# A change to a kernel

A Trainium2 kernel in raw Bass. Each change is traced through the code before it is run; then its result is given, and at the end why.

## The inputs

From the reference program:

~~~python
D_MODEL = 1024
BATCH = 1
SEQ = 256
DEPTH = 1
MIX_WIDTH = D_MODEL
MLA_WIDTH = MIX_WIDTH // 2
RET_WIDTH = MIX_WIDTH - MLA_WIDTH
MLA_HEADS = 4
MLA_NOPE_DIM = 128
MLA_ROPE_DIM = 64
MLA_QK_DIM = MLA_NOPE_DIM + MLA_ROPE_DIM
MLA_V_DIM = MLA_WIDTH // MLA_HEADS
MLA_Q_RANK = 256
MLA_KV_RANK = 128
Q_BLOCK = 128
RET_HEADS = 4
RET_HEAD_DIM = RET_WIDTH // RET_HEADS
RET_CHUNK = 128
MEM_TOKENS = 256
CROSS_HEADS = 4
CROSS_HEAD_DIM = D_MODEL // CROSS_HEADS
N_GROUPS = 4
EXPERTS_PER_GROUP = 8
N_EXPERTS = N_GROUPS * EXPERTS_PER_GROUP
TOP_K = 2
EXPERT_FF = 256
ROPE_BASE = 10000.0
EPS = 1e-6
NEG_INF = -1e30
IN_SPLITS = (MLA_Q_RANK, MLA_KV_RANK, MLA_ROPE_DIM, RET_WIDTH, RET_WIDTH, RET_WIDTH, RET_WIDTH)
IN_COLS = sum(IN_SPLITS)
D_RNN = D_MODEL
RG_HEADS = 4
RG_BLOCK = D_RNN // RG_HEADS
RG_C = 8.0
CONV4_WIDTH = 4
D_CONV = D_MODEL
CONV3_WIDTH = 3
D_FF = ((8 * D_MODEL + 3 * 256 - 1) // (3 * 256)) * 256
PLE_DIM = 256
W_IN = sum(IN_SPLITS_2)
def setup_inputs(seed=0):
    out = dict(first_inputs(seed))
    for name, value in second_inputs(seed + 1).items():
        if name != "x":
            out[name + "_2"] = value
    return out
def setup_inputs(seed=0):
    import zlib
    import numpy as np
    out = dict(_drawn_inputs(seed))
    spreads = {}
    factors = {'mla_q_norm_g': 7.698,
     'mla_kv_norm_g': 8.0,
     'mla_q_qk_g': 8.0,
     'mla_k_qk_g': 8.0,
     'ret_gn_g': 12.741,
     'cross_norm_g': 8.0,
     'mem_norm_g': 4.609,
     'cross_q_qk_g': 4.7,
     'cross_k_qk_g': 5.085,
     'b_rg_r_2': 200.0,
     'b_rg_i_2': 200.0,
     'g_ple_2': 200.0,
     'moe_norm_g': 8.0,
     'router_b_group': 8.0,
     'router_b_expert': 8.0,
     'g_mix_2': 8.0,
     'conv4_b_2': 64.0,
     'w_rg_r_2': 64.0,
     'w_rg_i_2': 38.0,
     'lru_lambda_2': 50.064,
     'g_ffn_2': 47.667,
     'p_2': 8.0,
     'conv4_w_2': 8.0,
     'w_ple_gate_2': 8.0,
     'w_ple_2': 8.0}
    for name, (base, spread) in spreads.items():
        noise = np.random.default_rng([zlib.crc32(name.encode()), seed]).standard_normal(out[name].shape)
        drawn = base * np.exp(spread * noise) if base else spread * noise
        out[name] = __import__('jax').numpy.asarray(drawn.astype(out[name].dtype))
    for name, factor in factors.items():
        out[name] = (out[name] * factor).astype(out[name].dtype)
    return out
~~~

## The kernel

This version passes the check below. Parts that the changes do not touch are left out, as marked.

~~~python
from contextlib import ExitStack
import numpy as np
import concourse.bass as bass
from concourse import mybir
F32 = mybir.dt.float32
F32R = mybir.dt.float32r
I32 = mybir.dt.int32
ALU = mybir.AluOpType
ACT = mybir.ActivationFunctionType
AX = mybir.AxisListType.X
P = 128
D = 1024
# ... lines 13 to 15 left out
SLOT = 2048
RING = 3
HEADS = 4
NOPE, ROPE, QK = 128, 64, 192
CROSS = 256
GROUPS, PER_GROUP = 4, 8
EXPERTS = GROUPS * PER_GROUP
# ... lines 23 to 59 left out
def program(nc, a, out, ctx):
    def sb(name, shape, dt=F32):
        return ctx.enter_context(nc.sbuf_tensor(name, shape, dt))
    sems = {}
    def sem(name):
        if name not in sems:
            sems[name] = ctx.enter_context(nc.semaphore(name))
        return sems[name]
    bank = [ctx.enter_context(nc.psum_tensor(f"bank{b}", [P, 512], F32)) for b in range(8)]
    stage = sb("stage", [P, RING, SLOT])
    w_hi = sb("w_hi", [P, RING, SLOT], F32R)
# ... lines 71 to 76 stand in the diff
    aT_lo = sb("aT_lo", [P, 2, 2 * P], F32R)
    cT_hi = sb("cT_hi", [P, 3, 2 * P], F32R)
    cT_lo = sb("cT_lo", [P, 3, 2 * P], F32R)
# ... lines 80 to 95 left out
    r_bias = sb("r_bias", [P, GROUPS + EXPERTS])
    CHOICES = GROUPS + EXPERTS
# ... lines 98 to 112 left out
    head_sums, head_inv, head_rstd = (sb(n, [P, 16]) for n in ("head_sums", "head_inv", "head_rstd"))
# ... lines 114 to 118 left out
    logits = sb("logits", [P, T, GROUPS + EXPERTS])
    diffs = sb("diffs", [P, T, GROUPS + PER_GROUP])
    exps = sb("exps", [P, T, GROUPS + PER_GROUP])
    route = sb("route", [P, 9, T * EXPERTS])
    lam_t = sb("lam_t", [P, 6, KD])
    half = sb("half", [P, 1])
# ... lines 125 to 131 left out
    arena = attention_memory.enter_context(nc.sbuf_tensor("arena", [P, arena_words], F32))
# ... lines 133 to 164 left out
    qk_r = [xs[:, :, 256 * w:256 * w + 256].rearrange("p t (h d) -> p t h d", h=HEADS) for w in (0, 1)]
    attention_memory.close()
    recurrent_memory = ExitStack()
    def rb(name, shape, dt=F32):
        return recurrent_memory.enter_context(nc.sbuf_tensor(name, shape, dt))
# ... lines 170 to 180 left out
    def eb(name, shape, dt=F32):
        return expert_memory.enter_context(nc.sbuf_tensor(name, shape, dt))
# ... lines 183 to 193 left out
    slot_gates = eb("slot_gates", [P, EXPERTS])
# ... lines 195 to 201 left out
    before = []
# ... lines 203 to 219 left out
    U_MOE = len(before)
    U_HEADS = U_MOE + 3 * EXPERTS
# ... lines 222 to 234 left out
        last += [columns(a["w_ple_gate_2"][0], 512 * c, 512, h) for h in range(2)]
    def cols_of(u):
# ... lines 237 to 246 stand in the diff
            self.hi_ready, self.lo_ready = sem(prefix + "w_hi_ready"), sem(prefix + "w_lo_ready")
            self.half_ready, self.unit_done = sem(prefix + "w_half_ready"), sem(prefix + "unit_done")
# ... lines 249 to 277 stand in the diff
                + ["cq", "ckv", "rq0", "rq1", "rk0", "rk1", "rs0", "rs1", "rs2", "ro0", "ro1"]
                + [f"{w}{n}" for w in ("qn", "qr", "kn", "kr") for n in (0, 1)]
# ... lines 280 to 282 left out
                + [f"catc{n}" for n in range(4)] + [f"moe{n}" for n in range(4)] + ["router", "logits", "rank"]
# ... lines 284 to 295 left out
    def product(eng, name):
        b, g = where[name]
        eng.wait_ge(filled[b - 4], g + 1)
        return bank[b]
# ... lines 300 to 312 left out
    small_loads += [
# ... lines 314 to 323 left out
        (r_bias[:, GROUPS:], a["router_b_expert"].to_broadcast([P, EXPERTS])),
# ... lines 325 to 327 left out
    for n, g in enumerate(("mla_q_qk_g", "mla_k_qk_g")):
        small_loads.append((nope_g[:, n:n + 1], a[g][0, 0:NOPE].rearrange("(p k) -> p k", k=1)))
        small_loads.append((rope_g[:, n], a[g][:, NOPE:QK].to_broadcast([P, ROPE])))
# ... lines 331 to 345 left out
    NORMS = ("mem", "attn", "crossq", "moe", "mix", "ffn", "ple", "final")
    TURNED = ("mem", "attn", "cat", "crossq", "catc", "moe", "mix", "ffn", "ple")
    def high_ready(eng, name, n):
        eng.wait_ge(sem("xT_hi"), 4 * TURNED.index(name) + n)
    def copy_half(eng, name, j, dst, scale):
        b = product(eng, name)
        return nc.scalar.activation(dst, b[:, 256 * j:256 * j + 256], ACT.Copy, scale=scale)
# ... lines 353 to 379 left out
    def routing(dve, then):
        tt, ts, stt = nc.vector.tensor_tensor, nc.vector.tensor_scalar, nc.vector.scalar_tensor_tensor
# ... lines 382 to 389 left out
        def first_of_largest(dst, src, best, n, signal=None):
# ... lines 391 to 409 left out
        then(tt(diffs[:, :, 0:GROUPS], g_logit, over(best, GROUPS), ALU.subtract))
        then(tt(biased, g_logit, r_bias[:, 0:GROUPS].unsqueeze(1).to_broadcast([P, T, GROUPS]), ALU.add))
        first_of_largest(group_hot, biased, best, GROUPS, "group_chosen")
        frees(nc.vector.tensor_copy(rank[:].rearrange("p t g -> p (t g)"), product(dve, "rank")[:, 0:(T + 1) * GROUPS]), "rank")
# ... lines 414 to 423 left out
        tt(diffs[:, :, GROUPS:], mine, over(best, PER_GROUP), ALU.subtract).then_inc(sem("route_diffs"), 1)
# ... lines 425 to 457 left out
    def _(sp):
        for t in range(T):
            sp.dma_start(xs[:, t], a["mem"][0, P * t:P * t + P]).then_inc(sem(f"mem_loaded{t}"), 16)
        load_unit(sp, *before[0], 0)
        load_unit(sp, *before[1], 1)
# ... lines 463 to 485 stand in the diff
            sp.wait_ge(lo_ready, U_HEADS)
            def of_group(w):
                return lambda e: w(first_expert + e)
            swiglu_loads(of_group(gate_w), of_group(up_w), of_group(down_w), 0, PER_GROUP, over)
            sp.wait_ge(over.lo_ready, PER_TURN)
        w_in2 = a["w_in_2"][0].rearrange("(p k) n -> p k n", k=KD)
        rg = [a[w][0].rearrange("h (k p) n -> h p k n", k=2) for w in ("w_rg_r_2", "w_rg_i_2")]
        with sp.Fori(0, HEADS) as h:
            for j, group in enumerate(HEAD_GROUPS):
                if group is None:
                    src = rg[j != RG_R][bass.ds(h, 1)].rearrange("h p k n -> p (h k) n")
                    load_unit(sp, src, 512, U_HEADS + j, UNITS_HEAD, h)
                else:
                    load_unit(sp, w_in2[:, :, bass.ds(h * 256 + group * D, 256)], 2048, U_HEADS + j, UNITS_HEAD, h)
        for n, unit in enumerate(middle):
            load_unit(sp, *unit, U_OUT2 + n)
        gu2 = a["w_gate_up_2"][0].rearrange("(p k) n -> p k n", k=KD)
        down2 = a["w_down_2"][0].rearrange("(c p k) n -> c p (k n)", k=2, p=P)
        swiglu_loads(lambda c: gu2[:, :, bass.ds(c * FF, FF)], lambda c: gu2[:, :, bass.ds(c * FF + D_FF, FF)],
                     lambda c: down2[bass.ds(c, 1)].rearrange("c p n -> p (c n)"), U_FFN, STEPS_FFN)
        for n, unit in enumerate(last):
            load_unit(sp, *unit, U_PLE + n)
        for n in range(4):
            t, at = n // 2, slice(512 * (n % 2), 512 * (n % 2) + 512)
            sp.wait_ge(sem("result"), n + 1)
            sp.dma_start(out[0].rearrange("(t p) d -> p t d", p=P)[:, t, at], embed[:, t, at]).then_inc(sem("stored"), 16)
        sp.wait_ge(sem("stored"), 16 * 4)
    @block.gpsimd
    def _(pool):
        nc.gpsimd.memset(eps_col[:], 1.0)
        nc.gpsimd.memset(half[:], 0.5).then_inc(sem("half_set"), 1)
        pool.wait_ge(sem("mem_loaded1"), 16)
        for dst, src in small_loads:
# ... lines 519 to 525 left out
    def _(act):
        for dst, src in first_loads:
# ... lines 528 to 538 left out
        def root(dst, src, inverse_ready, n=1):
            act.wait_ge(sem(inverse_ready), n)
            return nc.scalar.activation(dst, src, ACT.Sqrt)
# ... lines 542 to 547 left out
        def roots(name):
            n = NORMS.index(name) + 1
            root(rstd[:], inverse[:], "norm_inverse", n).then_inc(sem("norm_rstd"), 1)
            act.wait_ge(sem("norm_rstd"), n)
# ... lines 552 to 555 left out
        def high_parts(name, gain):
            for n in range(4):
                b = product(act, f"{name}{n}")
                if gain is None:
                    ins = nc.scalar.activation(xT_hi[:, 2 * n:2 * n + 2].rearrange("p k t -> p (k t)"), b[:, :], ACT.Copy)
                else:
                    for j in range(2):
                        k = 2 * n + j
                        ins = nc.scalar.activation(xT_hi[:, k], b[:, 256 * j:256 * j + 256], ACT.Copy, scale=norm_g[:, gain, k:k + 1])
                ins.then_inc(sem("xT_hi"), 1)
        def norm(src, ready, name, gain):
            squares(src, xs, ready)
            high_parts(name, gain)
            roots(name)
        def head_squares(src_of, n, width, name, junk):
            for m in range(n):
                to = junk[:, width * (m % 8):width * (m % 8) + width]
# ... lines 573 to 579 stand in the diff
            src = b[0:rows, 0:n]
            if len(dst.shape) == 3:
                src = src.rearrange("p (k n) -> p k n", k=dst.shape[1])
            return nc.scalar.activation(dst, src, ACT.Copy, **kw)
        act.wait_ge(sem("half_set"), 1)
        warm_up(ACT.Sqrt)
        squares(xs, k_cross, [("mem_loaded0", 16)])
# ... lines 587 to 591 left out
        def tables():
# ... lines 593 to 602 left out
            nc.scalar.activation(r_hi[:], r_w[:], ACT.Copy).then_inc(sem("router_hi"), 1)
        for c in range(2):
            splits_to(2 * c + 4)
            act.wait_ge(unit_done, 2 * c + 2)
            for t in range(T):
                ins = nc.scalar.activation(k_cross[:, t, 512 * c:512 * c + 512], pair(C_K + c)[t][:, :], ACT.Copy,
                                           scale=rstd[:, t:t + 1])
            ins.then_inc(chunk_freed[(C_K + c) % 2], 1)
# ... lines 611 to 617 stand in the diff
            for t in range(T):
                ins = nc.scalar.activation(v_cross[:, t, 512 * c:512 * c + 512], pair(C_V + c)[t][:, :], ACT.Copy,
                                           scale=rstd[:, t:t + 1])
            ins.then_inc(chunk_freed[(C_V + c) % 2], 1)
            if c == 0:
# ... lines 623 to 627 left out
                squares(x, xs, [("x_loaded", 16)])
# ... lines 629 to 634 left out
        for t in range(T):
            ins = nc.scalar.activation(latent[:, t], pair(C_LAT)[t][:, 0:448], ACT.Copy, scale=rstd[:, t:t + 1])
# ... lines 637 to 644 left out
        root(lat_rstd[:], lat_inv[:], "lat_inverse").then_inc(sem("lat_rstd"), 1)
        def wide_copy(c, u, dst, name=None):
            act.wait_ge(unit_done, u + 1)
            for t in range(T):
                ins = nc.scalar.activation(dst[:, t], pair(c)[t][:, :], ACT.Copy, scale=rstd[:, t:t + 1])
# ... lines 650 to 662 left out
        for c in range(2):
            for t in range(T):
                ins = nc.scalar.activation(q_mla[:, t, 2 * c:2 * c + 2].rearrange("p h d -> p (h d)"),
                                           pair(C_UQ + c)[t][:, 0:384], ACT.Copy)
# ... lines 667 to 673 left out
        for c in range(2):
            for t in range(T):
                src = pair(C_UKV + c)[t][:, :].rearrange("p (h w d) -> p h w d", h=2, w=2)
                nc.scalar.activation(k_mla[:, t, 2 * c:2 * c + 2, 0:NOPE], src[:, :, 0], ACT.Copy)
                ins = nc.scalar.activation(v_mla[:, t, 2 * c:2 * c + 2], src[:, :, 1], ACT.Copy)
            ins.then_inc(chunk_freed[(C_UKV + c) % 2], 1)
        chunk_read(act, C_UKV)
# ... lines 681 to 687 stand in the diff
                name = "qk"[w] + "nr"[positions] + str(n)
                if positions:
# ... lines 690 to 694 left out
        root(gn_rstd[:], gn_inv[:], "gn_inverse").then_inc(sem("gn_rstd"), 1)
        act.wait_ge(sem("norm_half"), NORMS.index("attn") + 1)
# ... lines 697 to 712 left out
        for c in range(2):
            splits_to(U_CQ + 2 * c + 4)
            wide_copy(C_CQ + c, U_CQ + 2 * c + 1, q_cross[:, :, 512 * c:512 * c + 512])
            chunk_read(act, C_CQ + c)
            for t in range(T):
# ... lines 718 to 729 stand in the diff
            act.wait_ge(sem("cross_top"), n + 1)
            b = bank[where[f"cs{n}"][0]]
# ... lines 732 to 739 left out
        splits_to(U_MOE + 2)
        norm(x, [("x_cross", 2)], "moe", MOE_G)
        for t in range(T):
            nc.scalar.activation(xs_hi[:, t], x[:, t], ACT.Copy, scale=rstd[:, t:t + 1]).then_inc(sem("xs_hi"), 1)
        frees(nc.scalar.activation(logitsT, product(act, "router")[0:CHOICES, 0:T * P], ACT.Copy), "router")
        b = product(act, "logits")
        for t in range(T):
            ins = nc.scalar.activation(logits[:, t], b[:, CHOICES * t:CHOICES * t + CHOICES], ACT.Copy, scale=rstd[:, t:t + 1])
# ... lines 748 to 750 left out
        def swiglu(name, base, steps, scale_of):
# ... lines 752 to 755 left out
            def high(e):
                act.wait_ge(sem(name + "_turned"), e + 1)
                nc.scalar.activation(aT_hi[:].rearrange("p k t -> p (k t)"), bank[6][:, :], ACT.Copy).then_inc(sem(name + "_aT_hi"), 1)
            def step(i, first=False):
                if not first:
                    split_hi(act, SLOT, base + 1, 3, i)
                split_hi(act, SLOT, base + 2, 3, i)
                tanhs(i)
                split_hi(act, SLOT, base + 3, 3, i)
                high(i)
            step(0, first=True)
            with act.Fori(1, steps - 1) as i:
                step(i)
            split_hi(act, SLOT, base + 1 + 3 * (steps - 1))
            split_hi(act, SLOT, base + 3 * steps - 1)
            tanhs(steps - 1)
            high(steps - 1)
        def experts(name, st, base, groups, before_sums=None):
            for k in range(KD):
                act.wait_ge(sem(name + "_gathered"), k + 1)
                gain = norm_g[:, MOE_G, k:k + 1]
                ins = nc.scalar.activation(xg_hi[:, k], part_bank(k)[:, 0:P], ACT.Copy, scale=gain)
                if groups > 1:
                    ins = nc.scalar.activation(later_hi[:, k], part_bank(k)[:, P:P * groups], ACT.Copy, scale=gain)
                ins.then_inc(sem(name + "_xg_hi"), 1)
            act.wait_ge(sem(name + "_gates"), 1)
            nc.scalar.activation(slot_gates[:, 0:PER_GROUP * groups], bank[7][:, 0:PER_GROUP * groups],
                                 ACT.Copy).then_inc(sem(name + "_slot_gates"), 1)
            def tanh_high(g, j, next_up):
                act.wait_ge(st.unit_done, g * PER_TURN + (up_unit(base, j) + 1))
                nc.scalar.activation(silu_t[:, 0], bank[6][:, 0:FF], ACT.Tanh, scale=0.5).then_inc(sem(name + "_tanh"), 1)
                if j == LAST and next_up:
                    nc.scalar.activation(xg_hi[:], later_hi[:, :, bass.ds(g * P, P)].bitcast(F32),
                                         ACT.Copy).then_inc(sem(name + "_moved"), 1)
                if next_up:
                    split_hi(act, SLOT, up_unit(base, j + 1), PER_TURN, g, st)
                act.wait_ge(sem(name + "_turned"), eighths(g, j + 1))
                nc.scalar.activation(flat3(aT_hi[:])[:, 0:FF], bank[7][:, 0:FF], ACT.Copy).then_inc(sem(name + "_aT_hi"), 1)
            def sums(g, done):
                act.wait_ge(st.unit_done, done)
                for c in range(2):
                    nc.scalar.activation(y_hi[:, c], bank[4 + c][:, :], ACT.Copy).then_inc(sem(name + "_y_hi"), 1)
            def step(g, j):
                if j:
                    split_hi(act, SLOT, up_unit(base, j) + 1, PER_TURN, g, st)
                split_hi(act, SLOT, gate_unit(base, j + 1), PER_TURN, g, st)
                tanh_high(g, j, True)
                if j == 0:
                    for n in range((groups + 1) // 2):
                        act.wait_ge(sem(name + "_sel_turned"), n + 1)
                        w = min(groups, 2)
                        nc.scalar.activation(token_of[:, 2 * n:2 * n + w].rearrange("p g t -> p (g t)"), bank[2 + n][:, 0:256 * w],
                                             ACT.Copy).then_inc(sem(name + "_banks_free"), 1)
                if j == 4:
                    act.wait_ge(sem(name + "_banks_free"), (groups + 1) // 2)
                    nc.scalar.activation(token_now[:], token_of[:, bass.ds(g, 1)].rearrange("p g t -> p (g t)").bitcast(F32),
                                         ACT.Copy).then_inc(sem(name + "_token_now"), 1)
                if j == PER_GROUP:
                    sums(g, g * PER_TURN + (up_unit(base, j) + 2))
# ... lines 815 to 839 left out
        nc.scalar.activation(xs[:, 0], x[:, 0], ACT.Copy, scale=rstd[:, 0:1]).then_inc(sem("mix_scaled"), 1)
        high_parts("mix", MIX_G)
        with act.Fori(0, HEADS) as h:
# ... lines 843 to 850 left out
            nc.scalar.activation(xpad[:, :, 3:259], blocks(bank[0]), ACT.Copy).then_inc(sem("rx_copied"), 1)
            unit(X_CONV)
            act.wait_ge(sem("conv4_done"), h + 1)
            nc.scalar.activation(rx_hi[:], rx[:].rearrange("p f t -> p (f t)"), ACT.Copy).then_inc(sem("rx_hi"), 1)
            done(GELU)
            nc.scalar.activation(y_sq[:], bank[1][:, :], ACT.Square)
            nc.scalar.activation(y_in[:], bank[1][:, :], ACT.Copy).then_inc(sem("y_copied"), 1)
# ... lines 858 to 861 left out
            nc.scalar.activation(c_in[:], bank[2][:, :], ACT.Copy).then_inc(sem("c_copied"), 1)
# ... lines 863 to 887 left out
            nc.scalar.activation(flat3(mT_hi[:])[:, bass.ds(h * 512, 512)], merged[:], ACT.Copy, scale=0.5).then_inc(sem("mT_hi"), 1)
# ... lines 889 to 891 left out
        act.wait_ge(sem("norm_half"), NORMS.index("ffn") + 1)
# ... lines 893 to 897 left out
        act.wait_ge(sem("norm_half"), NORMS.index("ple") + 1)
        act.wait_ge(unit_done, U_PLE + 1)
        for c in range(2):
            for t in range(T):
                ins = nc.scalar.activation(embed[:, t, 512 * c:512 * c + 512], pair(C_PLE + c)[t][:, :], ACT.Copy)
# ... lines 903 to 909 left out
        stats(x, xs, [("x_ple", 3)], "final")
    @block.vector
    def _(dve):
# ... lines 913 to 922 left out
        tt, ts, stt = nc.vector.tensor_tensor, nc.vector.tensor_scalar, nc.vector.scalar_tensor_tensor
        def inverse_of(dst, src, width, ready, n, signal):
            dve.wait_ge(sem(ready), n)
            then(ts(dst, src, 1.0 / width, EPS, ALU.mult, ALU.add))
            nc.vector.reciprocal(dst, dst).then_inc(sem(signal), 1)
        def low_half(name, j, lo, hi, gain):
            b = bank[where[name][0]]
            return stt(lo, b[:, 256 * j:256 * j + 256], gain, hi.bitcast(F32), ALU.mult, ALU.subtract)
        def low_parts(name, gain):
            for n in range(4):
                high_ready(dve, name, n + 1)
                b = bank[where[f"{name}{n}"][0]]
                if gain is None:
                    ins = tt(flat3(xT_lo[:, 2 * n:2 * n + 2]), b[:, :], flat3(xT_hi[:, 2 * n:2 * n + 2]).bitcast(F32), ALU.subtract)
# ... lines 937 to 941 left out
        def stats(src, junk, ready, name):
# ... lines 943 to 945 left out
            inverse_of(inverse[:], sums[:], D, "norm_sums", NORMS.index(name) + 1, "norm_inverse")
        def halves(name):
            dve.wait_ge(sem("norm_rstd"), NORMS.index(name) + 1)
            ts(half_rstd[:], rstd[:], 0.5, None, ALU.mult).then_inc(sem("norm_half"), 1)
        def norm(ready, name, gain):
            stats(x, xs, ready, name)
            low_parts(name, gain)
            halves(name)
        def rope(src, dst, lo, hi, ta, tb):
# ... lines 955 to 961 left out
            tt(dst[:, :, :, 0:n], dst[:, :, :, 0:n], ta, ALU.subtract)
# ... lines 963 to 966 left out
        stats(xs, k_cross, [("mem_loaded1", 16)], "mem")
        dve.wait_ge(sem("first_loaded"), 16 * len(first_loads))
        splits_to(1)
        low_parts("mem", MEM_G)
# ... lines 971 to 978 stand in the diff
        ins.then_inc(sem("kc_scaled"), 1)
        dve.wait_ge(sem("constants_loaded"), 16 * len(small_loads))
# ... lines 981 to 985 left out
        then(ts(angle[:, 3], angle[:, 3], MAGIC, None, ALU.subtract))
# ... lines 987 to 992 left out
        stats(x, xs, [("x_loaded", 16)], "attn")
# ... lines 994 to 1023 left out
        nc.vector.tensor_copy(k_mla[:, :, :, NOPE:QK], latent[:, :, 384:448].unsqueeze(2).to_broadcast([P, T, HEADS, ROPE]))\
            .then_inc(sem("k_pe_placed"), 1)
        splits_to(U_RG + 2)
        for n in range(2):
            b = product(dve, f"rs{n}")
            frees(tt(r_s0[:, 2 * n:2 * n + 2], b[:, :].rearrange("p (h q) -> p h q", h=2), decay[:, 2 * n:2 * n + 2], ALU.mult), f"rs{n}")
        b = product(dve, "rs2")
# ... lines 1031 to 1033 left out
        gained = heads4(flat3(hidden[:]), ROPE)
        for w, v in enumerate((q_mla, k_mla)):
            gain = rope_g[:, w].unsqueeze(1).unsqueeze(1).to_broadcast([P, T, HEADS, ROPE])
# ... lines 1037 to 1044 stand in the diff
        tt(qk_r[1], qk_r[1], k_rstd.to_broadcast([P, T, HEADS, ROPE]), ALU.mult).then_inc(sem("qk_turned"), 1)
        for t in range(T):
            b = product(dve, f"ro{t}")
# ... lines 1048 to 1056 left out
        for t in range(T):
            b = bank[where[f"ro{t}"][0]]
            for h in range(HEADS):
                m = 4 * t + h
                ins = ts(xs[:, t, 512 + 128 * h:640 + 128 * h], b[:, 128 * h:128 * h + 128], gn_mv[:, m, 0:1],
                         gn_rstd[:, m:m + 1], ALU.subtract, ALU.mult)
            frees(ins, f"ro{t}")
        been_read(dve, "ro1")
        for t in range(T):
            stt(xs[:, t, 512:1024], xs[:, t, 512:1024], half_rstd[:, t:t + 1], gn_g[:], ALU.mult, ALU.mult).then_inc(sem("gn_gained"), 1)
# ... lines 1067 to 1071 left out
        for t in range(T):
            tt(xs[:, t, 512:1024], xs[:, t, 512:1024], r_gate[:, t], ALU.mult).then_inc(sem("cat_scaled"), 1)
        splits_to(U_OUT + 2)
        for n in range(3):
            b, at = product(dve, f"s{n}"), 0 if n == 0 else 2 + 2 * n
# ... lines 1077 to 1086 left out
        for t in range(T):
            b = product(dve, f"o{t}")
            ins = tt(xs[:, t, 0:512].rearrange("p (h d) -> p h d", h=HEADS), b[:, :].rearrange("p (h d) -> p h d", h=HEADS),
# ... lines 1090 to 1100 left out
        splits_to(U_CQ + 2)
        add_chunk(1, C_OUT, U_OUT, "x_attn")
        norm([("x_attn", 2)], "crossq", CROSS_G)
# ... lines 1104 to 1116 stand in the diff
            then(nc.vector.tensor_reduce(top[:, 2 * n:2 * n + 2], b[:, :].rearrange("p (h k) -> p h k", h=2), AX, ALU.max))
            stt(neg_top[:, 2 * n:2 * n + 2], top[:, 2 * n:2 * n + 2], -1.0, q_scale[:, 2 * n:2 * n + 2],
                ALU.mult, ALU.mult).then_inc(sem("cross_top"), 1)
# ... lines 1120 to 1122 left out
        for n in range(4):
            t, pair_of = n // 2, n % 2
            b = product(dve, f"co{n}")
            ins = tt(xs[:, t, 512 * pair_of:512 * pair_of + 512].rearrange("p (h d) -> p h d", h=2),
                     b[:, :].rearrange("p (h d) -> p h d", h=2),
                     exp_inv[:, 2 * n:2 * n + 2].unsqueeze(2).to_broadcast([P, 2, CROSS]), ALU.mult)
            frees(ins, f"co{n}")
        low_parts("catc", None)
        splits_to(U_MOE + 1)
# ... lines 1132 to 1147 left out
        splits_to(U_MOE + 2)
        add_chunk(1, C_CO, U_CO, "x_cross")
        norm([("x_cross", 2)], "moe", MOE_G)
        for t in range(T):
            dve.wait_ge(sem("xs_hi"), t + 1)
            stt(xs_lo[:, t], x[:, t], rstd[:, t:t + 1], xs_hi[:, t].bitcast(F32), ALU.mult, ALU.subtract).then_inc(sem("xs_lo"), 1)
        routing(dve, then)
        def swiglu(name, base, steps, gate_of):
            def hiddens(e):
# ... lines 1157 to 1159 left out
                for t in range(T):
                    dve.wait_ge(sem(name + "_silu"), e * 2 + (t + 1))
                    stt(hidden[:, t], bank[4 + t][:, FF:2 * FF], gate_of(t, e), silu_g[:, t], ALU.mult, ALU.mult)\
                        .then_inc(sem(name + "_hidden"), 1)
            def low(e):
                dve.wait_ge(sem(name + "_aT_hi"), e + 1)
                tt(flat3(aT_lo[:]), bank[6][:, :], flat3(aT_hi[:]).bitcast(F32), ALU.subtract).then_inc(sem(name + "_aT_lo"), 1)
            def step(i, first=False):
                if not first:
                    split_lo(dve, SLOT, base + 1, 3, i)
                split_lo(dve, SLOT, base + 2, 3, i)
                hiddens(i)
                split_lo(dve, SLOT, base + 3, 3, i)
                low(i)
            step(0, first=True)
            with dve.Fori(1, steps - 1) as i:
                step(i)
            split_lo(dve, SLOT, base + 1 + 3 * (steps - 1))
            hiddens(steps - 1)
            split_lo(dve, SLOT, base + 3 * steps - 1)
            low(steps - 1)
# ... lines 1181 to 1185 left out
        def experts(name, st, base, groups, signal, before_sums=None):
            for k in range(KD):
                dve.wait_ge(sem(name + "_xg_hi"), k + 1)
                gain = norm_g[:, MOE_G, k:k + 1]
                ins = stt(xg_lo[:, k], part_bank(k)[:, 0:P], gain, xg_hi[:, k].bitcast(F32), ALU.mult, ALU.subtract)
                if groups > 1:
                    ins = stt(later_lo[:, k], part_bank(k)[:, P:P * groups], gain, later_hi[:, k].bitcast(F32),
                              ALU.mult, ALU.subtract)
                ins.then_inc(sem(name + "_xg_lo"), 1)
            dve.wait_ge(sem(name + "_slot_gates"), 1)
            def hidden_low(g, j, next_up, last_down_unit=None):
# ... lines 1197 to 1209 left out
                tt(flat3(aT_lo[:])[:, 0:FF], bank[7][:, 0:FF], flat3(aT_hi[:])[:, 0:FF].bitcast(F32),
                   ALU.subtract).then_inc(sem(name + "_aT_lo"), 1)
            def sums(g):
                for c in range(2):
                    dve.wait_ge(sem(name + "_y_hi"), g * 2 + (c + 1))
                    tt(y_lo[:, c], bank[4 + c][:, :], y_hi[:, c].bitcast(F32), ALU.subtract).then_inc(sem(name + "_y_lo"), 1)
# ... lines 1216 to 1221 left out
            def step(g, j):
                if j:
                    split_lo(dve, SLOT, up_unit(base, j) + 1, PER_TURN, g, st)
                split_lo(dve, SLOT, gate_unit(base, j + 1), PER_TURN, g, st)
                hidden_low(g, j, True)
                if j == PER_GROUP:
                    sums(g)
                if j == PER_GROUP + 1:
                    add(g)
# ... lines 1231 to 1245 left out
        experts("moe", main, U_MOE, GROUPS, "x_moe", early_head_splits)
        with dve.If(over_flag[0] > 0):
# ... lines 1248 to 1253 left out
            ts(over_n[:], over_n[:], float(P), None, ALU.subtract).then_inc(sem("over_chain"), 1)
# ... lines 1255 to 1257 left out
            for u in range(2):
                split_lo(dve, SLOT, u, st=over)
# ... lines 1260 to 1262 left out
        stats(x, xs, [("x_moe", 4)], "mix")
        halves("mix")
        ts(xs[:, 1], x[:, 1], rstd[:, 1:2], None, ALU.mult).then_inc(sem("mix_scaled"), 1)
        split_lo(dve, SLOT, U_HEADS + 1)
# ... lines 1267 to 1270 left out
        with dve.Fori(0, HEADS) as h:
# ... lines 1272 to 1276 left out
            def unit(j):
                split_lo(dve, 512 if j in (RG_R, RG_I) else SLOT, U_HEADS + j, UNITS_HEAD, h)
# ... lines 1279 to 1293 left out
            tt(rx_lo[:], rx[:].rearrange("p f t -> p (f t)"), rx_hi[:].bitcast(F32), ALU.subtract).then_inc(sem("rx_lo"), 1)
# ... lines 1295 to 1318 left out
            link(nc.vector.reciprocal(q_inv[:], q_inv[:]))
            ts(decay_a[:], q_inv[:], 2.0, -1.0, ALU.mult, ALU.add)
# ... lines 1321 to 1327 stand in the diff
            link(tt(q_inv[:], root_tau[:].rearrange("p f t -> p (f t)"), q_inv[:], ALU.mult))
            link(tt(u_in[:], u_in[:], q_inv[:], ALU.mult))
# ... lines 1330 to 1334 left out
            split_lo(dve, SLOT, U_HEADS + 9, UNITS_HEAD, h)
            dve.wait_ge(sem("gr_tanh"), h + 1)
            stt(y_in[:], gr_tanh[:], 1.0, y_in[:], ALU.add, ALU.mult)
            split_lo(dve, SLOT, U_HEADS + 10, UNITS_HEAD, h)
            dve.wait_ge(sem("gc_tanh"), h + 1)
            link(stt(y_conv, gc_tanh[:], 1.0, y_conv, ALU.add, ALU.mult))
            stt(merged[:], y_in[:], 0.5, y_conv, ALU.mult, ALU.add).then_inc(sem("merged"), 1)
            dve.wait_ge(sem("mT_hi"), h + 1)
            stt(flat3(mT_lo[:])[:, bass.ds(h * 512, 512)], merged[:], 0.5,
                flat3(mT_hi[:])[:, bass.ds(h * 512, 512)].bitcast(F32), ALU.mult, ALU.subtract).then_inc(sem("mT_lo"), 1)
# ... lines 1345 to 1351 left out
        dve.wait_ge(sem("norm_half"), NORMS.index("ffn") + 1)
# ... lines 1353 to 1358 left out
        frees(tt(flat3(aT_lo[:]), bank[where["pT"][0]][:, :], flat3(aT_hi[:]).bitcast(F32), ALU.subtract), "pT")
# ... lines 1360 to 1367 left out
        stats(x, xs, [("x_ple", 4)], "final")
        dve.wait_ge(sem("norm_rstd"), len(NORMS))
# ... lines 1370 to 1375 left out
    def _(pe):
# ... lines 1377 to 1386 left out
        def wide_unit(u, c, h, cols, th, tl, xt=None):
            s = u % RING
            pe.wait_ge(lo_ready, u + 1)
            for k in range(4):
                if xt is not None and k % 2 == 0:
                    been_read(pe, f"{xt}{2 * h + k // 2}")
                for t in range(T):
                    kk, at = 4 * h + k, cols * k
                    ins = three(pair(c)[t][:, 0:cols], th[:, kk, P * t:P * t + P], tl[:, kk, P * t:P * t + P],
                                w_hi[:, s, at:at + cols], w_lo[:, s, at:at + cols], start=kk == 0, stop=kk == KD - 1)
            ins.then_inc(unit_done, 1)
        def wide(c, u, cols=512, xt=None, th=xT_hi, tl=xT_lo, free=True):
            if free:
                chunk_free(c)
            for h in range(2):
                wide_unit(u + h, c, h, cols, th, tl, xt)
# ... lines 1403 to 1447 left out
        pe.wait_ge(lo_ready, U_UQ + 1)
# ... lines 1449 to 1461 left out
        pe.wait_ge(lo_ready, U_UKV + 1)
# ... lines 1463 to 1605 left out
        def experts(name, st, base, groups):
# ... lines 1607 to 1621 left out
            def columns_of(which, u0, g, first=False):
                pe.wait_ge(st.lo_ready, g * PER_TURN + (u0 + 1))
# ... lines 1624 to 1630 left out
            def down(g, j, u0):
                pe.wait_ge(st.lo_ready, g * PER_TURN + (u0 + 1) if u0 != last_down(base, groups) else u0 + 1)
# ... lines 1633 to 1662 left out
            def step(g, j):
                gate_up(g, j)
                if j == PER_GROUP + 1:
                    bring_back(g)
                if j:
                    down(g, j - 1, up_unit(base, j) + 1)
                turn_hidden(g, j)
                if j == 0:
                    for n in range(groups):
                        for t in range(T):
                            at = 256 * (n % 2) + P * t
                            ins = transpose(bank[2 + n // 2][:, at:at + P], slot_of[:, t, P * n:P * n + P].bitcast(F32))
                        if n % 2 or groups == 1:
                            ins.then_inc(sem(name + "_sel_turned"), 1)
# ... lines 1677 to 1687 left out
        def swiglu(name, base, steps):
            def columns_of(which, u0, per, i):
# ... lines 1690 to 1693 left out
                pe.wait_ge(lo_ready, count(u0 + 1, per, i))
# ... lines 1695 to 1702 left out
            def down(e, u0, per, i, first=False, last_step=False):
                pe.wait_ge(lo_ready, count(u0 + 1, per, i))
# ... lines 1705 to 1724 left out
            def step(i, first=False):
                pe.wait_ge(sem(name + "_hidden"), i * 2)
                columns_of(0, base - 1, 3, i)
                columns_of(1, base, 3, i)
                down(i - 1, base + 1, 3, i, first=first)
                turn_hidden(i)
# ... lines 1731 to 1738 left out
        with pe.Fori(0, HEADS) as h:
            def features(j, b):
                pe.wait_ge(lo_ready, h * UNITS_HEAD + (U_HEADS + j + 1))
# ... lines 1742 to 1750 left out
            def block_diagonal(j, b):
                pe.wait_ge(lo_ready, h * UNITS_HEAD + (U_HEADS + j + 1))
# ... lines 1753 to 1786 left out
        pe.wait_ge(lo_ready, U_PLE + 1)
# ... lines 1788 to 1821 left out
~~~

## The check

Each version is built for the chip and then run in the instruction-level simulator with its race detector on. The run must end, and the outputs must be finite and agree with the reference within bounds. A version can fail by a data race, a semaphore race, a deadlock, NaN or inf, wrong values, a read of memory that it has not written, or a refusal by the build. The simulator fills memory that was never written with NaN and refuses most reads of bytes that still belong to an earlier tile. The race detector takes semaphore waits and drains, with what follows from them, as order. Queue order serves between TensorE's matmuls and transposes, except in the row-tile case below; on another engine it does not order a compute instruction's write after an earlier compute instruction's read, whatever the distance. It also counts as data races, when nothing orders them, two engines on one PSUM bank and 32-partition quadrant, reads included; two matmuls from different row tiles of one tiling mode into one bank and quadrant; and two Pool instructions in which different Q7 cores both read or both write the same 16 partitions, the cores being counted from each operand's start partition. A wait on an engine's compute instruction covers its earlier compute instructions. Most reads of SBUF or PSUM bytes last written under another tensor's name are refused, padding included.

## Change 1, to the kernel above

~~~diff
--- before.py
+++ after.py
@@ -71,6 +71,8 @@
     w_lo = sb("w_lo", [P, RING, SLOT], F32R)
     x = sb("x", [P, T, D])
     xs = sb("xs", [P, T, D])
+    with nc.sbuf_tensor("ahead_of_ring", [P, 2, SLOT], F32) as ahead_of_ring:
+        pass
     xT_hi = sb("xT_hi", [P, KD, 2 * P], F32R)
     xT_lo = sb("xT_lo", [P, KD, 2 * P], F32R)
     aT_hi = sb("aT_hi", [P, 2, 2 * P], F32R)
@@ -237,10 +239,19 @@
         if u < U_MOE:
             return before[u][1]
         return 2048
+    ahead = {U_MOE + 3: xs[:].rearrange("p t d -> p (t d)"),
+             U_MOE + 4: ahead_of_ring[:, 0], U_MOE + 5: ahead_of_ring[:, 1]}
+    def raw(st, u0):
+        if st is main and u0 in ahead:
+            return ahead[u0]
+        return stage[:, u0 % RING]
     def count(u0, per=0, i=0):
         return i * per + u0 if per else u0
-    def slot_uses(u0, per=0, i=0):
-        return i * (16 * per // RING) + 16 * (u0 // RING + 1) if per else 16 * (u0 // RING + 1)
+    def slot_uses(u0, per=0, i=0, st=None):
+        uses = u0 // RING + 1
+        if st is main and u0 > max(ahead):
+            uses -= 1
+        return i * (16 * per // RING) + 16 * uses if per else 16 * uses
     class Stream:
         def __init__(self, prefix):
             self.landed = [sem(f"{prefix}weights_landed{s}") for s in range(RING)]
@@ -249,29 +260,36 @@
     main, over = Stream(""), Stream("over_")
     hi_ready, lo_ready, unit_done = main.hi_ready, main.lo_ready, main.unit_done
     def load_unit(sp, src, cols, u0, per=0, i=0, st=main):
+        if st is main and u0 in ahead and not per:
+            sp.dma_start(raw(st, u0)[:, 0:cols], src).then_inc(sem(f"ahead_landed{u0 - min(ahead)}"), 16)
+            return
+        back = 2 * RING if st is main and u0 - RING in ahead else RING
         if u0 >= RING or per:
-            sp.wait_ge(st.hi_ready, count(u0 - RING + 1, per, i))
-            sp.wait_ge(st.lo_ready, count(u0 - RING + 1, per, i))
+            sp.wait_ge(st.hi_ready, count(u0 - back + 1, per, i))
+            sp.wait_ge(st.lo_ready, count(u0 - back + 1, per, i))
         s = u0 % RING
         dst = stage[:, s, 0:cols]
         if len(src.shape) == 3:
             dst = dst.rearrange("p (k n) -> p k n", k=src.shape[1])
         sp.dma_start(dst, src).then_inc(st.landed[s], 16)
     def split_hi(act, cols, u0, per=0, i=0, st=main):
-        s = u0 % RING
-        act.wait_ge(st.landed[s], slot_uses(u0, per, i))
+        s, src = u0 % RING, raw(st, u0)
+        if st is main and u0 in ahead:
+            act.wait_ge(sem(f"ahead_landed{u0 - min(ahead)}"), 16)
+        else:
+            act.wait_ge(st.landed[s], slot_uses(u0, per, i, st))
         if u0 >= RING:
             act.wait_ge(st.unit_done, count(u0 - RING + 1, per, i))
         half = cols // 2
-        nc.scalar.activation(w_hi[:, s, 0:half], stage[:, s, 0:half], ACT.Copy).then_inc(st.half_ready, 1)
-        nc.scalar.activation(w_hi[:, s, half:cols], stage[:, s, half:cols], ACT.Copy).then_inc(st.hi_ready, 1)
+        nc.scalar.activation(w_hi[:, s, 0:half], src[:, 0:half], ACT.Copy).then_inc(st.half_ready, 1)
+        nc.scalar.activation(w_hi[:, s, half:cols], src[:, half:cols], ACT.Copy).then_inc(st.hi_ready, 1)
     def split_lo(dve, cols, u0, per=0, i=0, st=main):
-        s = u0 % RING
+        s, src = u0 % RING, raw(st, u0)
         half = cols // 2
         dve.wait_ge(st.half_ready, count(u0 + 1, per, i))
-        nc.vector.tensor_tensor(w_lo[:, s, 0:half], stage[:, s, 0:half], w_hi[:, s, 0:half].bitcast(F32), ALU.subtract)
+        nc.vector.tensor_tensor(w_lo[:, s, 0:half], src[:, 0:half], w_hi[:, s, 0:half].bitcast(F32), ALU.subtract)
         dve.wait_ge(st.hi_ready, count(u0 + 1, per, i))
-        nc.vector.tensor_tensor(w_lo[:, s, half:cols], stage[:, s, half:cols], w_hi[:, s, half:cols].bitcast(F32),
+        nc.vector.tensor_tensor(w_lo[:, s, half:cols], src[:, half:cols], w_hi[:, s, half:cols].bitcast(F32),
                                 ALU.subtract).then_inc(st.lo_ready, 1)
     products = ([f"mem{n}" for n in range(4)] + ["vec"] + [f"kc{n}" for n in range(4)]
                 + [f"attn{n}" for n in range(4)]
@@ -463,23 +481,28 @@
         sp.dma_start(x[:], a["x"][0].rearrange("(t p) d -> p t d", p=P)).then_inc(sem("x_loaded"), 16)
         for u in range(2, U_MOE):
             load_unit(sp, *before[u], u)
-        def swiglu_loads(gate_of, up_of, down_of, base, steps, st=main):
+        def swiglu_loads(gate_of, up_of, down_of, base, steps, st=main, wait_ahead=False):
             def step(i, per=3):
                 n = 0 if per else 3 * i
                 load_unit(sp, gate_of(i + 1), 2048, base + n + 2, per, i, st)
+                if wait_ahead and not per and i == 0:
+                    sp.wait_ge(sem("norm_rstd"), NORMS.index("moe") + 1)
                 load_unit(sp, up_of(i + 1), 2048, base + n + 3, per, i, st)
+                if wait_ahead and not per and i == 0:
+                    product(sp, "router")
                 load_unit(sp, down_of(i), 2048, base + n + 4, per, i, st)
             load_unit(sp, gate_of(0), 2048, base, st=st)
             load_unit(sp, up_of(0), 2048, base + 1, st=st)
-            step(0, per=0)
-            with sp.Fori(1, steps - 1) as i:
+            for i in range(3):
+                step(i, per=0)
+            with sp.Fori(3, steps - 1) as i:
                 step(i)
             load_unit(sp, down_of(steps - 1), 2048, base + 3 * steps - 1, st=st)
         def expert(w, k):
             rows = a[w][0].rearrange("e (p k) n -> e p (k n)", k=k)
             return lambda e: rows[bass.ds(e, 1)].rearrange("e p n -> p (e n)")
         gate_w, up_w, down_w = expert("expert_w_gate", KD), expert("expert_w_up", KD), expert("expert_w_down", 2)
-        swiglu_loads(gate_w, up_w, down_w, U_MOE, EXPERTS)
+        swiglu_loads(gate_w, up_w, down_w, U_MOE, EXPERTS, wait_ahead=True)
         with sp.If(overflow(sp) > 0):
             first_expert = sp.value_load(over_i[0:1, 1:2], min_val=0, max_val=EXPERTS - PER_GROUP)
             sp.wait_ge(hi_ready, U_HEADS)
@@ -573,7 +596,7 @@
                 ins = nc.scalar.activation(to, src_of(m), ACT.Square, accum_out=head_sums[:, m:m + 1])
                 if m == 7 and n > 8:
                     then(ins)
-            ins.then_inc(sem(name + "_sums"), 1)
+            ins.then_inc(sem("heads_sums"), 1)
         def copy_to(dst, name, rows=P, **kw):
             b = product(act, name)
             n = int(np.prod(dst.shape[1:]))
@@ -611,7 +634,7 @@
         chunk_read(act, C_K)
         chunk_read(act, C_K + 1)
         head_squares(lambda m: k_cross[:, m // 4, 256 * (m % 4):256 * (m % 4) + 256], 8, 256, "kc", flat3(xs[:]))
-        root(head_rstd[:, 0:8], head_inv[:, 0:8], "kc_inverse").then_inc(sem("kc_rstd"), 1)
+        root(head_rstd[:, 0:8], head_inv[:, 0:8], "heads_inverse", 1).then_inc(sem("heads_rstd"), 1)
         for c in range(2):
             splits_to(2 * c + 8)
             act.wait_ge(unit_done, 2 * c + 6)
@@ -681,7 +704,7 @@
         chunk_read(act, C_UKV + 1)
         act.wait_ge(sem("k_pe_placed"), 1)
         head_squares(lambda m: (q_mla if m < 8 else k_mla)[:, m // 4 % 2, m % 4], 16, QK, "qk", turned[:, 2048:])
-        root(head_rstd[:], head_inv[:], "qk_inverse").then_inc(sem("qk_rstd"), 1)
+        root(head_rstd[:], head_inv[:], "heads_inverse", 2).then_inc(sem("heads_rstd"), 1)
         splits_to(U_OUT + 2)
         def turned_copies(w, dst, positions=False):
             for n in range(2):
@@ -718,12 +741,12 @@
                 for h in (2 * c, 2 * c + 1):
                     ins = nc.scalar.activation(xs[:, t, 256 * h:256 * h + 256], q_cross[:, t, 256 * h:256 * h + 256], ACT.Square,
                                                accum_out=head_sums[:, 4 * t + h:4 * t + h + 1])
-        ins.then_inc(sem("qc_sums"), 1)
+        ins.then_inc(sem("heads_sums"), 1)
         for n in (0, 2):
             for j in range(2):
                 ins = copy_half(act, f"qc{n}", j, q_crossT[:, 2 * n + j], cqk_g[:, 0, j:j + 1])
             frees(ins, f"qc{n}")
-        root(head_rstd[:, 0:8], head_inv[:, 0:8], "qc_inverse").then_inc(sem("qc_rstd"), 1)
+        root(head_rstd[:, 0:8], head_inv[:, 0:8], "heads_inverse", 3).then_inc(sem("heads_rstd"), 1)
         warm_up(ACT.Exp)
         for n in range(4):
             t, pair_of = n // 2, n % 2
@@ -971,8 +994,8 @@
         halves("mem")
         splits_to(2)
         splits_to(6)
-        inverse_of(head_inv[:, 0:8], head_sums[:, 0:8], CROSS, "kc_sums", 1, "kc_inverse")
-        dve.wait_ge(sem("kc_rstd"), 1)
+        inverse_of(head_inv[:, 0:8], head_sums[:, 0:8], CROSS, "heads_sums", 1, "heads_inverse")
+        dve.wait_ge(sem("heads_rstd"), 1)
         for m in range(8):
             part_ = k_cross[:, m // 4, 256 * (m % 4):256 * (m % 4) + 256]
             ins = ts(part_, part_, head_rstd[:, m:m + 1], None, ALU.mult)
@@ -1037,8 +1060,8 @@
             then(tt(gained, v[:, :, :, NOPE:QK], gain, ALU.mult))
             rope(gained, qk_r[w], 0, 32, heads4(tmp_a[:, 0:256], 32), heads4(tmp_b[:, 0:256], 32)).then_inc(sem("qk_turned"), 1)
             dve.wait_ge(sem("qk_turned"), w + 1)
-        inverse_of(head_inv[:], head_sums[:], QK, "qk_sums", 1, "qk_inverse")
-        dve.wait_ge(sem("qk_rstd"), 1)
+        inverse_of(head_inv[:], head_sums[:], QK, "heads_sums", 2, "heads_inverse")
+        dve.wait_ge(sem("heads_rstd"), 2)
         ts(q_scale[:], head_rstd[:, 0:8], QK ** -0.5, None, ALU.mult)
         k_rstd = head_rstd[:, 8:16].rearrange("p (t h) -> p t h", t=T).unsqueeze(3)
         tt(k_mla[:, :, :, 0:NOPE], k_mla[:, :, :, 0:NOPE], k_rstd.to_broadcast([P, T, HEADS, NOPE]), ALU.mult)
@@ -1104,13 +1127,13 @@
         dve.wait_ge(sem("router_hi"), 1)
         tt(r_lo[:], r_w[:], r_hi[:].bitcast(F32), ALU.subtract).then_inc(sem("router_lo"), 1)
         splits_to(U_CQ + 6)
-        inverse_of(head_inv[:, 0:8], head_sums[:, 0:8], CROSS, "qc_sums", 1, "qc_inverse")
+        inverse_of(head_inv[:, 0:8], head_sums[:, 0:8], CROSS, "heads_sums", 3, "heads_inverse")
         for n in (1, 3):
             b = product(dve, f"qc{n}")
             for j in range(2):
                 ins = ts(q_crossT[:, 2 * n + j], b[:, 256 * j:256 * j + 256], cqk_g[:, 0, j:j + 1], None, ALU.mult)
             frees(ins, f"qc{n}")
-        dve.wait_ge(sem("qc_rstd"), 1)
+        dve.wait_ge(sem("heads_rstd"), 3)
         then(ts(q_scale[:], head_rstd[:, 0:8], CROSS ** -0.5, None, ALU.mult))
         for n in range(4):
             b = product(dve, f"cs{n}")
@@ -1321,7 +1344,7 @@
             unit(G_C)
             done(B_CONV)
             y_conv = conv3[:].rearrange("p f t -> p (f t)")
-            tt(y_conv, bank[4][:, :], y_conv, ALU.mult).then_inc(sem("b_read"), 1)
+            tt(y_conv, bank[4][:, :], y_conv, ALU.mult)
             dve.wait_ge(sem("i_tanh"), h * 2 + 2)
             stt(u_in[:], i_tanh[:].rearrange("p f t -> p (f t)"), 1.0, rx[:].rearrange("p f t -> p (f t)"), ALU.add, ALU.mult)
             dve.wait_ge(sem("root_tau"), h + 1)
~~~

### Trace

1. The hunks, in order:
 - `ahead_of_ring` `[P, 2, SLOT]` F32 is opened and closed just before `xT_hi`/`xT_lo`.
 - `ahead` maps units U_MOE+3, +4, +5 to `xs` and to the two halves of `ahead_of_ring`; `raw` picks the source, and `slot_uses` drops one use after U_MOE+5.
 - `load_unit`, `split_hi`, `split_lo`: new destination, new semaphores `ahead_landed0..2`, wait distance `back`.
 - `swiglu_loads`: three steps unrolled, `Fori(3, steps - 1)`, two waits in step 0 for the experts.
 - `kc/qk/qc` `_sums`, `_inverse`, `_rstd` become `heads_*` with counts 1, 2, 3 on ACT and DVE.
 - The `b_read` increment on the bank 4 product is removed.

2. Placement. `ahead_of_ring` takes 2·2048·4 = 16384 bytes per partition. After it closes, `xT_hi` takes 8·256·4 = 8192 and `xT_lo` the same. The overlay is exact and permanent space does not grow. `xs` flattened is 2·1024 = 2048 words, one unit. Expert sources are 2-D, `"e p n -> p (e n)"`, 2048 columns, so the early return in `load_unit`, which skips the 3-D rearrangement, has matching shapes. All destinations are SBUF, legal for an SP DMA.

3. Unit numbering, with B = U_MOE. gate0=B, up0=B+1, gate1=B+2, up1=B+3, down0=B+4, gate2=B+5, up2=B+6, down1=B+7, gate3=B+8. The unrolled steps load: i=0: 2, 3, 4; i=1 (n=3): 5, 6, 7; i=2 (n=6): 8, 9, 10. The loop at i=3 starts with `base + 2` and per=3, which is B+11. It waits for 9 + (B+2-3+1) = B+9, meaning that B+8 is split. At i=30 it loads B+92, 93, 94, and the final down is B+95. Nothing is lost or loaded twice.

4. Is a stage slot overwritten early? B+6 has `u0 - RING` = B+3 in `ahead`, so back=6 and the waits are `hi_ready` and `lo_ready` ≥ B+1: unit B, the last user of that stage slot, is split. B+7 and B+8 similarly wait for B+2 and B+3. B+9 uses back=3 and waits B+7, so B+6 is split. In the loop, `u0 - RING` is B-1, B or B+1, none in `ahead`, so the distance is 3. The slots are safe.

5. Landed counts. B+3..B+5 cover each residue modulo 3 once. Up to a unit u > B+5, its slot would have u//3+1 uses, and one went elsewhere: `uses -= 1` is exact. For i > 0 the added 16·per/3 is unchanged. Head, FFN and last units lie above B+5 and share the deduction; units at or below B+2 do not. The DMA for B+6 waits until B is split, so ACT's wait for B's landing precedes the next increment of that semaphore: two DMAs in flight never share it. The skill's DMA page requires the full 16 per in-flight transfer; the ahead units each have their own semaphore and wait for 16.

6. `split_hi` tests `u0 in ahead` without `not per`. Could a looped split hit B+3..B+5 for every group? `step(g, 0)` splits B+2 and B+3; `step(g, 1)` splits B+4, B+5, B+6; `step(g, 2)` starts at B+7. The loop ranges are left out. In the printed lines, j=0 waits absolutely on `_sel_turned`, so it stands once, while `j == PER_GROUP + 1` calls `add(g)`, so the body reaches j=9. A turn is eight steps, giving 2..9 and units B+7..B+30. With j=0 and 1 as prologue, the ahead units are split once. The printed lines point to safety without showing the range itself.

7. Other users of the changed helpers. FFN bases lie above B+5, and `ahead` is not hit. For `over`, `st is main` is false both in `raw` and in the counts. Over has 8 steps: 0, 1, 2, then `Fori(3, 7)`. FFN has 2816/256 = 11: `Fori(3, 10)`. Counts with per=0 equal the former ones.

8. Write of `xs` by the B+3 DMA. Earlier users are the transposes of `catc` and the junk of the moe squares on ACT and DVE. SP waits `norm_rstd` ≥ index(moe)+1. That root waits on `norm_inverse`, which DVE raises on the reciprocal after its stats and after `norm_sums` from ACT. Both junk writes are covered, and the `catc` reads precede `x_cross`, which precedes the squares. After this norm the printed moe code reads `x` (`xs_hi` comes from `x`); `logits` takes `rstd` afterwards, so the moe transposes carry unscaled data. The next printed write of `xs` is the mix stats after `x_moe` ≥ 4, behind expert work that needs the splits of B+3 (`hi_ready`, `lo_ready` into PE). This closes for printed lines.

9. Write over `xT_hi`/`xT_lo` by B+4 and B+5. SP first waits `product(sp, "router")`, PE's increment for the router result. `logitsT` is copied from it, so the later `logits` product does not need xT. The wait covers the router matmuls and the earlier PE reads; DVE's reads of `xT_hi` in `low_parts` precede the `xT_lo` those matmuls needed. The B+5 load follows on the same SP sequence. The bytes are written and read under `ahead_of_ring`. The next use as xT is mix: ACT writes all of `xT_hi` and DVE all of `xT_lo` before the heads read them. Those writes follow `x_moe`, whose chain passes through the splits' semaphores, so ACT's own write after read is ordered too. No name mismatch appears.

10. Can SP's new waits form a cycle? Before them B, B+1 and B+2 are issued; B+2 waits only for B-1 to be split. The moe norm and router need `splits_to(U_MOE + 2)`, units through B+1. Units B+3 onward are needed in the expert steps. No cycle.

11. `heads_*`. ACT sums 1 → DVE waits 1, inverse 1 → ACT root waits 1, rstd 1 → DVE waits 1; the same for 2 and 3. ACT raises sums 2 after its wait on inverse 1, which follows DVE's wait on sums 1. DVE raises inverse 2 after ACT's wait 1 by way of sums 2. ACT raises rstd 2 after inverse 2, which follows DVE's wait on rstd 1. Round 3 is alike. Within a count each threshold has one possible increment. `head_squares` is called for `kc` and `qk`, and `qc` increments separately: exactly three.

12. `b_read`. No printed line waits on it; the heads' PE lines are partly left out and are not guessed at. Does removal unorder the DVE reuse of `y_conv`? Between that write and `link(stt(y_conv, ...))` stand `link(tt(q_inv...))` and further linked operations, and a wait on a later DVE instruction covers the earlier one. Semaphores go down by seven and up by three.

13. Weighing. No fault follows from the printed lines. The riskiest access is the DMA of B+4 and B+5 over xT, closed by `product(sp, "router")`; next is the missing `per` test of step 6, closed by the turn structure. The residual risk is in unseen lines: the loop range, a hidden user of `xs` or xT in the experts, a hidden wait on `b_read`. The forecast is that the version passes.

Verdict before the run: it passes the check (chance of passing: 84 in 100).

### Result

The version passed the check.

## Why change 1 passed

A near version failed with a data race:

~~~text
RaceCondition: Single-core race (core 0)
WRITE(xs) without proper synchronization with prior op WRITE(xs) that updates ahead_landed0 to 32, but this WRITE only waited on ahead_landed0 >= 16. Both are SDMA packets (numbered per (queue, engine) ring, over the whole run, in the order their producers registered them): prior is packets on HWDGE queue of SP (qSPDynamicHW) engines 0,1,2,3,4,5,6,7,8,9,10,11,12,13,14,15 (#47 on engine 0); current is packets on HWDGE queue of SP (qSPDynamicHW) engines 0,1,2,3,4,5,6,7,8,9,10,11,12,13,14,15 (#50 on engine 0): same ring (engine 0), but no packet from #47 up to (not including) #50 carries DMB or W [cut]
[cut]
~~~

From that version to this one:

~~~diff
--- before.py
+++ after.py
@@ -261,5 +261,5 @@
     hi_ready, lo_ready, unit_done = main.hi_ready, main.lo_ready, main.unit_done
     def load_unit(sp, src, cols, u0, per=0, i=0, st=main):
-        if st is main and u0 in ahead:
+        if st is main and u0 in ahead and not per:
             sp.dma_start(raw(st, u0)[:, 0:cols], src).then_inc(sem(f"ahead_landed{u0 - min(ahead)}"), 16)
             return
~~~

The easiest break is the SP loop `with sp.Fori(3, steps - 1) as i:`. Its `load_unit` calls keep the loop-relative indices `base + n + 3` and `base + n + 4` with `n = 0`. For the experts these are U_MOE+3 and U_MOE+4 on every trip, the same numbers as two keys of `ahead`, though at i=3 the real units are U_MOE+12 and U_MOE+13. Only `and not per` in `load_unit` tells the cases apart. With it, looped loads wait on `hi_ready` and `lo_ready` and fill `stage`. Only the unrolled units use `xs` and `ahead_of_ring`, once each.

The near version lacks those words. Its early return skips both waits and sends each trip's up load to `xs`. The counts fit: the unrolled load takes `ahead_landed0` to 16, trip 3 likely to 32, and trip 4 likely is the current write, three packets later (#47 to #50), one per load of a trip. By the message the current write had waited only for 16 (SP has no wait of its own on `ahead_landed0`; ACT's wait reaches it through `hi_ready`), so nothing ordered the two writes. The rule is the message's: a later DMA's write to the same bytes must be ordered after the prior one's completion, here by a wait that its increment reaches. The Trainium skill's DMA page agrees that DMAs on the same engine or queue are not ordered by it, and that the completion semaphore is what orders them. The run's pass says nothing further about a chip.

The trace in hindsight. The forecast was right. Step 4 decided the load side: "In the loop, `u0 - RING` is B-1, B or B+1, none in `ahead`". Those values are right, but u0 itself is B+2, B+3 or B+4, and two of these are keys. The step took the stage path for granted and never cited `not per`, the condition that gives it. Step 6 looked at the missing `per` test in `split_hi` only, and step 13 ranked the overlay on xT first. Steps 6, 8, 9 and 12 rested partly on left-out lines: the experts' loop range and unit helpers, hidden users of `xs` and xT, and a hidden wait on `b_read`. The pass settles these for the simulator.

To carry over. When some units of a ring are redirected by a lookup on their index, evaluate that index for the looped calls too: a loop-relative base can equal a key on every trip, so check that the lookup excludes the looped case on each side that uses it.
